# A change to a kernel

A Trainium2 kernel in raw Bass. Each change is traced through the code before it is run; then its result is given, and at the end why.

## The inputs

From the reference program:

~~~python
D_MODEL = 1024
BATCH = 1
SEQ = 256
DEPTH = 2
EPS = 1e-6
SB_HEADS = 8
SB_HEAD_DIM = D_MODEL // 16
SB_WIDTH = SB_HEADS * SB_HEAD_DIM
SB_BLOCK = 128
GLA_HEADS = 4
GLA_DV = D_MODEL // 8
GLA_DK = GLA_DV // 2
GLA_KW = GLA_HEADS * GLA_DK
GLA_VW = GLA_HEADS * GLA_DV
GLA_GATE_RANK = 16
GLA_GATE_NORM = 16.0
GLA_CHUNK = 64
AB_SPLITS = [SB_WIDTH, 2 * SB_WIDTH, 3 * SB_WIDTH,
             3 * SB_WIDTH + GLA_KW, 3 * SB_WIDTH + 2 * GLA_KW,
             3 * SB_WIDTH + 2 * GLA_KW + GLA_VW,
             3 * SB_WIDTH + 2 * GLA_KW + 2 * GLA_VW]
AB_IN = 3 * SB_WIDTH + 2 * GLA_KW + 2 * GLA_VW + GLA_GATE_RANK
AB_MIX = SB_WIDTH + GLA_VW
SGU_WIDTH = 2 * D_MODEL
SGU_GROUPS = 8
SGU_GROUP_DIM = SGU_WIDTH // SGU_GROUPS
SGU_CHUNK = 128
PEER_HEADS = 8
PEER_TOPK = 16
N_KEYS = 128
N_EXPERTS = N_KEYS * N_KEYS
PEER_QDIM = 256
PEER_QHALF = PEER_QDIM // 2
PEER_TOKEN_BLOCK = 128
kernel_name = "hybrid_sb_gla_sgu_peer"
_drawn_inputs = setup_inputs
def setup_inputs(seed: int = 0) -> dict:
    key = jax.random.key(seed)
    ks = jax.random.split(key, 20)
    n_even = (DEPTH + 1) // 2
    n_odd = DEPTH // 2
    nrm = jax.random.normal
    f32 = jnp.float32
    return {
        "x": nrm(ks[0], (BATCH, SEQ, D_MODEL), f32),
        "norm_mix": 1.0 + 0.02 * nrm(ks[1], (DEPTH, D_MODEL), f32),
        "norm_ffn": 1.0 + 0.02 * nrm(ks[2], (DEPTH, D_MODEL), f32),
        "ab_w_in": nrm(ks[3], (n_even, D_MODEL, AB_IN), f32) * D_MODEL ** -0.5,
        "ab_w_alpha2": nrm(ks[4], (n_even, GLA_GATE_RANK, GLA_KW), f32) * GLA_GATE_RANK ** -0.5,
        "ab_b_alpha2": 0.1 * nrm(ks[5], (n_even, GLA_KW), f32),
        "ab_gla_norm": 1.0 + 0.02 * nrm(ks[6], (n_even, GLA_VW), f32),
        "ab_w_out": nrm(ks[7], (n_even, AB_MIX, D_MODEL), f32) * AB_MIX ** -0.5,
        "c_w_in": nrm(ks[8], (n_odd, D_MODEL, 2 * SGU_WIDTH), f32) * D_MODEL ** -0.5,
        "c_v_norm": 1.0 + 0.02 * nrm(ks[9], (n_odd, SGU_WIDTH), f32),
        "c_w_spatial": nrm(ks[10], (n_odd, SGU_GROUPS, SGU_CHUNK, SGU_CHUNK), f32) * SGU_CHUNK ** -0.5,
        "c_b_spatial": 1.0 + 0.02 * nrm(ks[11], (n_odd, SGU_GROUPS, SGU_CHUNK), f32),
        "c_w_out": nrm(ks[12], (n_odd, SGU_WIDTH, D_MODEL), f32) * SGU_WIDTH ** -0.5,
        "peer_w_q": nrm(ks[13], (DEPTH, D_MODEL, PEER_HEADS * PEER_QDIM), f32) * D_MODEL ** -0.5,
        "peer_subkeys": nrm(ks[14], (DEPTH, PEER_HEADS, 2, N_KEYS, PEER_QHALF), f32) * PEER_QHALF ** -0.5,
        "peer_u": nrm(ks[15], (DEPTH, N_EXPERTS, D_MODEL), f32) * D_MODEL ** -0.5,
        "peer_v": nrm(ks[16], (DEPTH, N_EXPERTS, D_MODEL), f32) * PEER_HEADS ** -0.5,
        "final_norm": 1.0 + 0.02 * nrm(ks[17], (D_MODEL,), f32),
    }
def setup_inputs(seed=0):
    import zlib
    import numpy as np
    out = dict(_drawn_inputs(seed))
    spreads = {}
    factors = {}
    for name, (base, spread) in spreads.items():
        noise = np.random.default_rng([zlib.crc32(name.encode()), seed]).standard_normal(out[name].shape)
        drawn = base * np.exp(spread * noise) if base else spread * noise
        out[name] = __import__('jax').numpy.asarray(drawn.astype(out[name].dtype))
    for name, factor in factors.items():
        out[name] = (out[name] * factor).astype(out[name].dtype)
    return out
~~~

## The kernel

This version passes the check below. Parts that the changes do not touch are left out, as marked.

~~~python
import concourse.bass as bass
from concourse import mybir
from collections import namedtuple
from contextlib import ExitStack
P = 128
NBLK = 2
T = P * NBLK
D = 1024
KT = D // P
CH = 512
EPS = 1e-6
SBH, SBD = 8, 64
GH, GDK, GDV, GC = 4, 64, 128, 64
RANK = 16
GATE_NORM = 16.0
SGW, SGG, SGC = 2048, 8, 256
PH, TOPK, NK = 8, 16, 128
NE = PH * TOPK
NEG = -1.0e30
LOWEST = -3.0e38
SLOTS = 10
STEPS = NE
PARTS = 4
PHEADS = PH // PARTS
PQ = 2 * PHEADS
WB = 4
BATCHES = 6
N_CONSTS = 2
N_MASKS = 14
IDENT_MASKS = 2
MIX_COLS, GLA_COLS, ALPHA_COLS, BIAS_COLS = 0, 2 * KT, 2 * KT + GH, 2 * KT + GH + 2
GAIN_COLS = BIAS_COLS + SGG
VNORM_COLS = GAIN_COLS + 3 * KT
N_COLS = VNORM_COLS + SGW // P
LAST_COL = 11
VNORM_COL = 14
def banks_of(kind, args):
    return {"TRANSPOSE": lambda: 2 * len(args[0]), "PROJQK": lambda: 4, "PROJV": lambda: NBLK,
            "RANK": lambda: 1, "ALPHA": lambda: 1, "GQ": lambda: 1, "GK": lambda: 1, "GG": lambda: 1, "GV": lambda: 1,
            "KD": lambda: 2, "GS": lambda: NBLK, "KV": lambda: 2 if args[0] == 0 else 1, "SOUT": lambda: 1,
            "GLAREAD": lambda: 1, "GLAT": lambda: 1,
            "VEC": lambda: 2, "VVEC": lambda: 2,
            "QPROD": lambda: 1, "QDOT": lambda: 1,
            "ZPROJ": lambda: 1, "MIXG": lambda: 1, "MIXT": lambda: 1, "MIXO": lambda: 1,
            }.get(kind, lambda: 0)()
TAKES = {"HTAKE": "TRANSPOSE", "STAKE": "SOUT", "GLATAKE": "GLAT", "QTAKE": "QPROD", "DTAKE": "QDOT", "QMORE": "QPROD", "ZMORE": "ZPROJ", "OMORE": "MIXO",
         "ZTAKE": "ZPROJ", "GTAKE": "MIXG", "TTAKE": "MIXT", "OTAKE": "MIXO"}
PIECES_OF = {"QMORE": 4, "ZMORE": 2, "OMORE": 2}
def first_chunk_holds(layer, m):
    return layer == 0 and m == 0
def chunks_of(kind, args):
    if kind == "QPROD":
        layer, b, m, heads = args
        return int(layer == 1 or (b == 0 and not first_chunk_holds(layer, m)))
    if kind in ("GG", "GV"):
        return int(kind == "GG" and args[0] == 0)
    return {"PROJQK": 2, "PROJV": 1, "GQ": 1, "WOUT": 2, "ZPROJ": 1, "MIXO": 2}.get(kind, 0)
def in_batch(i):
    if i < 2:
        return [(hd, 0, 0) for hd in range(4 * i, 4 * i + 4)]
    return [(hd, kb, 1) for hd in (2 * i - 4, 2 * i - 3) for kb in range(NBLK)]
STICK_BANK = (0, 1, 2, 3, 0, 1)
GAINS = ("ffn0", "ffn1", "final")
ALL = tuple(range(PHEADS))
TILES = 2 * PHEADS
Z_PIECES = 4
O_PIECES = 8
Z_ORDER = ((4, 5, 6, 7, 0, 1, 2, 3), (3, 2, 4, 5, 6, 7, 0, 1))
LOW_ROOMS = ((0, 1), (2, 3))
SCORES_ROOM, Z_HIGH_ROOM, Z_LOW_ROOM = 4, 5, 6
N_ROOMS = 7
TK_PARTS = 6
def gather_with(layer, b, *schedules):
    behind = {}
    for step, stage in (entry for schedule in schedules for entry in schedule):
        behind.setdefault(step, []).append(stage)
    out, at = [("ACC", layer, b)], 0
    for step in range(STEPS):
        if step in behind or step + 1 == STEPS:
            out.append(("GATHER", layer, b, at, step + 1))
            out += behind.get(step, [])
            at = step + 1
    return out
def transposed(norm, *blocks):
    return [("TRANSPOSE", blocks, norm), ("HTAKE", blocks, norm)]
def scored(layer, b, m, heads):
    q = (layer, b, m, heads)
    return [("QPROD", *q)] + [("QMORE", *q, i) for i in range(1, 2 * len(heads))] + [("QTAKE", *q), ("QDOT", *q)]
def projected(at, layer, b, m, gap=2):
    q = (layer, b, m, ALL)
    steps = [int(at + gap * i) for i in range(TILES)]
    done = steps[-1] + 1
    return ([(steps[0], ("QPROD", *q))] + [(steps[i], ("QMORE", *q, i)) for i in range(1, TILES)]
            + [(done, ("QTAKE", *q)), (done + 1, ("QDOT", *q)), (done + 3, ("DTAKE", *q))])
def ranked_now(layer, b, hd):
    out = [("TOPK", layer, b, hd, part) for part in range(TK_PARTS)]
    return out[:4] + [("GEXP", layer, b, hd)] + out[4:]
def ranked(at, layer, b, hd, gap=1):
    out = [(at + gap * part, ("TOPK", layer, b, hd, part)) for part in range(TK_PARTS)]
    return out[:4] + [(at + gap * 4, ("GEXP", layer, b, hd))] + out[4:]
def normed(at, name, b):
    vec = [(at + 1, ("VEC", name, b))] if name in GAINS else []
    return [(at, ("NORM", name, (b,)))] + vec + [(at + 1, ("NMEAN", name, b)), (at + 2, ("NSCALE", name, b))]
def normed_now(name, *blocks):
    return [("NORM", name, blocks)] + [(part, name, b) for b in blocks for part in ("NMEAN", "NSCALE")]
def mixed(at, b, k):
    return [(at, ("MIXG", b, k)), (at + 2, ("GTAKE", b, k)), (at + 3, ("MIXT", b, k)), (at + 5, ("TTAKE", b, k))]
def trunk_for(b, gap, order, between={}):
    out = [(0, ("QKEYS", 1))] if b == 0 else []
    out += [(1, ("ADD", 0, b))] + normed(2, "mix1", b) + [(5, ("TRANSPOSE", (b,), "mix1")), (6, ("HTAKE", (b,), "mix1"))]
    at = 7
    for j in order:
        steps = [int(at + gap * q) for q in range(Z_PIECES)]
        out += [(steps[0], ("ZPROJ", b, j))] + [(steps[q], ("ZMORE", b, j, q)) for q in range(1, Z_PIECES)]
        end = steps[-1]
        at += gap * Z_PIECES
        out += [(end + 1, ("ZTAKE", b, j))]
        if j == 7:
            out += [(end + 2, ("VNORM", b)), (int(at), ("VVEC", b, 0)), (end + 4, ("VMEAN", b)), (end + 5, ("VSCALE", b, 0))]
        elif j < 4:
            if j == 0:
                out += [(int(at), ("VVEC", b, 1)), (int(at) + 1, ("VSCALE", b, 1))]
            if order[0] == 4:
                out += mixed(end, b, j)
            elif j == 0:
                for i, k in enumerate((2, 3, 0)):
                    out += mixed(int(at) + 2 + 2 * i, b, k)
            elif j == 1:
                out += mixed(end + 1, b, j)
        if j in between:
            out += projected(at, 1, *between[j], gap)
            at += gap * TILES
    for n in range(2):
        steps = [int(at + gap * q) for q in range(O_PIECES)]
        out += [(steps[0], ("MIXO", b, n))] + [(steps[q], ("OMORE", b, n, q)) for q in range(1, O_PIECES)]
        at += gap * O_PIECES
        out += [(steps[-1] + 2, ("OTAKE", b, n))]
    at = steps[-1] + 2
    out += normed(at + 1, "ffn1", b) + [(at + 4, ("TRANSPOSE", (b,), "ffn1")), (at + 5, ("HTAKE", (b,), "ffn1"))]
    return sorted(out + projected(at + 5, 1, b, 0, 1.5) + ranked(at + 14, 1, b, 0), key=lambda entry: entry[0])
def ranks_for(b):
    return (ranked(0, 1, b, 1) + projected(1, 1, b, 1, 1.5) + ranked(12, 1, b, 2, 2) + ranked(25, 1, b, 3, 2)
            + ranked(39, 1, b, 4, 2) + ranked(52, 1, b, 5, 2) + ranked(68, 1, b, 6, 2) + ranked(83, 1, b, 7, 2))
def parts_for(b):
    return ranks_for(b) + projected(25, 1, b, 2) + projected(53, 1, b, 3)
def parts_of_layer0():
    out = [(0, ("SOUT", 1)), (1, ("STAKE", 1)), (1, ("GLASTAT", 1)), (2, ("GLAMEAN", 1)), (3, ("GLAOUT", 1)),
           (4, ("GLAT", 1)), (5, ("GLATAKE", 1)), (6, ("SPATIAL",)), (20, ("CAUSAL",))]
    out += [(step, ("OUT", 1, n, q)) for n, steps in enumerate(((2, 3, 6, 7), (4, 5, 8, 9))) for q, step in enumerate(steps)]
    out += ranked(0, 0, 0, 1) + [(10, ("OADD", 1))] + normed(11, "ffn0", 1)
    out += [(15, ("TRANSPOSE", (1,), "ffn0")), (16, ("HTAKE", (1,), "ffn0"))]
    return (out + projected(12, 0, 0, 1, 1) + ranked(20, 0, 0, 2) + projected(17, 0, 1, 1, 3) + ranked(26, 0, 0, 3)
            + projected(27, 0, 0, 2) + projected(35, 0, 1, 2, 4) + ranked(38, 0, 0, 4, 2) + projected(39, 0, 0, 3)
            + ranked(49, 0, 0, 5, 2) + projected(49, 0, 1, 3, 4) + ranked(61, 0, 0, 6, 2) + projected(65, 0, 1, 0, 4)
            + ranked(73, 0, 0, 7, 2) + ranked(85, 0, 1, 0, 2) + ranked(97, 0, 1, 1, 2) + ranked(109, 0, 1, 2, 2)
            + ranked(121, 0, 1, 3))
def rest_of_layer0():
    return ranked(4, 0, 1, 4, 2) + ranked(18, 0, 1, 5, 2) + ranked(32, 0, 1, 6, 2) + ranked(46, 0, 1, 7, 2)
PLAN = ([("COLS",)] + normed_now("mix0", 0) + normed_now("mix0", 1) + transposed("mix0", 0, 1)
        + [("PROJQK",), ("STICKZ", 0), ("STICKZ", 1), ("SOFT", 0), ("SOFTLN", 0), ("LOG", 0), ("SOFT", 1), ("SOFTLN", 1),
           ("LOG", 1), ("PROJV",), ("RANK",), ("QKEYS", 0), ("STICKE", 0), ("ALPHA",), ("STICKE", 1), ("GQ",), ("GK",),
           ("GG", 0), ("KD",), ("GG", 1), ("GS",), ("GV", 0), ("WOUT",), ("SOUT", 0), ("STAKE", 0), ("KV", 0),
           ("OUT", 0, 0, 0), ("OUT", 0, 0, 1), ("GLAREAD", 0), ("OUT", 0, 1, 0), ("OUT", 0, 1, 1),
           ("GLASTAT", 0), ("GLAMEAN", 0), ("GLAOUT", 0), ("GLAT", 0), ("GLATAKE", 0), ("OUT", 0, 0, 2), ("OUT", 0, 0, 3), ("OUT", 0, 1, 2), ("OUT", 0, 1, 3),
           ("VEC", "ffn0", 0), ("STICKZ", 2), ("STICKZ", 3), ("OADD", 0), *normed_now("ffn0", 0),
           ("TRANSPOSE", (0,), "ffn0"), ("HTAKE", (0,), "ffn0")]
        + scored(0, 0, 0, (0,)) + [("DTAKE", 0, 0, 0, (0,)), ("STICKZ", 4), ("STICKZ", 5), ("SOFT", 2, 3, 4, 5)]
        + ranked_now(0, 0, 0)
        + [("SOFTLN", 2, 3, 4, 5), ("GV", 1), ("LOG", 2, 3, 4, 5)] + scored(0, 0, 0, (1,))[:-1]
        + [("STICKE", 2), ("STICKE", 3), ("KV", 1), ("QDOT", 0, 0, 0, (1,)), ("DTAKE", 0, 0, 0, (1,)),
           ("STICKE", 4), ("STICKE", 5), ("GLAREAD", 1)]
        + gather_with(0, 0, parts_of_layer0())
        + gather_with(0, 1, trunk_for(0, 1.9, Z_ORDER[0]), rest_of_layer0())
        + gather_with(1, 0, ranks_for(0), trunk_for(1, 1.6, Z_ORDER[1], {4: (0, 2), 0: (0, 3)}))
        + gather_with(1, 1, [(1, ("ADD", 1, 0))], parts_for(1), normed(14, "final", 0) + [(16, ("STORE", 0))])
        + [("FINISH",)])
IDS_ORDER = {stage[1:]: k for k, stage in enumerate(s for s in PLAN if s[0] == "GEXP")}
Place = namedtuple("Place", "bank chunk x_writes banks")
def walk():
    bank = chunk = x_writes = 0
    banks, chunks = {}, {}
    for kind, *args in PLAN:
        first = (TAKES[kind], *args[:PIECES_OF.get(kind, len(args))]) if kind in TAKES else (kind, *args)
        banks[kind, *args] = banks[first] if kind in TAKES else bank
        if first == (kind, *args):
            shared = kind == "QPROD" and args[0] == 0 and args[1] == 1 and args[2] > 0
            chunks[first] = chunks["QPROD", 0, 0, *args[2:]] if shared else chunk
        yield kind, args, Place(banks[kind, *args], chunks.get(first, chunk), x_writes, banks)
        bank += banks_of(kind, args)
        chunk += chunks_of(kind, args)
        x_writes += kind in ("ADD", "OADD") or (kind == "OTAKE" and args[1] == 1)
def half_uses(kind, args, places):
    if kind == "ZPROJ":
        return (places["ZMORE", *args, 1], places["ZMORE", *args, 3])
    if kind == "MIXO":
        return tuple(places["OMORE", *args, q] for q in (1, 3, 5, 7))
    if kind == "QPROD":
        last = (0, 1, *args[2:]) if args[0] == 0 else args
        done = places["QMORE", *last, TILES - 1] if len(args[3]) == PHEADS else places["QTAKE", *args]
        return (done, done)
    return None
def weight_rooms():
    places = {stage: at for at, stage in enumerate(PLAN)}
    last_mix = [max(places["MIXT", b, k] for k in range(4)) for b in range(NBLK)]
    spans = {SCORES_ROOM: [(places["TOPK", 0, 1, PH - 1, TK_PARTS - 1], places["VEC", "final", 0])]}
    for room in (Z_HIGH_ROOM, Z_LOW_ROOM):
        spans[room] = [(last_mix[0], places["ZTAKE", 1, Z_ORDER[1][0]]), (last_mix[1], len(PLAN))]
    kept = {("ZPROJ", 1, 3): ("ZPROJ", 0, 3), ("ZPROJ", 1, 2): ("ZPROJ", 0, 2), ("QPROD", 1, 1, 3, ALL): ("QPROD", 1, 0, 3, ALL)}
    kept_halves = {("ZPROJ", 0, 3): (0, 1), ("ZPROJ", 0, 2): (0,), ("QPROD", 1, 0, 3, ALL): (0, 1)}
    used_until, fills, pinned, homes = [-1] * N_ROOMS, [0] * N_ROOMS, set(), {}
    rooms, numbers, fresh = [], [], []
    for kind, args, at in walk():
        for i in range(chunks_of(kind, args)):
            name, n = (kind, *args), len(rooms)
            uses = half_uses(kind, args, places)
            place, number, new = [], [], []
            for half in range(2):
                if uses is None:
                    room, wait = 2 * (n % 2) + half, "used"
                    used_until[room] = places["OUT", 1, i, 3] if kind == "WOUT" else places[name]
                elif name in kept and half in kept_halves[kept[name]]:
                    room, wait = homes[kept[name]][half], None
                    pinned.discard(room)
                    used_until[room] = uses[half]
                else:
                    begin, end = places[name], uses[2 * i + half]
                    if kind == "MIXO" and i:
                        begin = places["OMORE", *args, 4]
                    choice = []
                    for r in range(N_ROOMS):
                        free_from, ok = used_until[r], r < SCORES_ROOM
                        for a, z in spans.get(r, ()):
                            if a < begin and end < z:
                                free_from, ok = max(free_from, a), True
                        if ok and free_from < begin and r not in pinned:
                            choice.append((free_from, r))
                    forced = name == ("ZPROJ", 0, 2) and half == 0
                    free_from, room = max(choice, key=lambda c: c[1]) if forced else min(choice)
                    wait = "used" if used_until[room] == free_from else "span"
                    used_until[room] = end
                if wait:
                    fills[room] += 1
                place.append(room)
                number.append(fills[room])
                new.append(wait)
                if half in kept_halves.get(name, ()):
                    pinned.add(room)
            rooms.append(place)
            numbers.append(number)
            fresh.append(new)
            homes[name] = place
    return rooms, numbers, fresh
ROOMS, FILLS, LOADS = weight_rooms()
HALVES = {}
for _stage in PLAN:
    if (_stage[0] == "ZMORE" and _stage[3] == 1) or (_stage[0] == "OMORE" and _stage[3] in (1, 3, 5)):
        HALVES[_stage] = len(HALVES) + 1
BANKS = {}
QUERIES = {}
for _kind, _args, _at in walk():
    BANKS[_kind, *_args] = _at.bank
    if _kind == "QPROD":
        QUERIES[*_args,] = len(QUERIES) % 3
def trunk(nc, x_in, cols, ab_w_in, ab_w_rank, ab_w_alpha2, ab_w_out, c_w_in, c_spatial, c_w_out,
          peer_w_q, peer_keys, peer_uv, out):
    f32, i32, u32 = mybir.dt.float32, mybir.dt.int32, mybir.dt.uint32
    ALU = mybir.AluOpType
    ACT = mybir.ActivationFunctionType
    AX = mybir.AxisListType
    ctx = ExitStack()
    with ctx:
        def sb(name, shape, dt=f32):
            return ctx.enter_context(nc.sbuf_tensor(name, shape, dt))
        def sem(name):
            return ctx.enter_context(nc.semaphore(name))
        x = sb("x", [P, NBLK, D])
        h = sb("h", [P, NBLK, D])
        hT = sb("hT", [P, KT, T])
        mixT = sb("mixT", [P, KT, T])
        weights = sb("weights", [P, 2, KT, CH])
        ring = sb("ring", [P, SLOTS, 2 * D])
        z = sb("z", [P, 2 * SGW])
        scores = sb("scores", [P, 2 * PH * NK])
        scores1 = sb("scores1", [P, 2 * PH * NK])
        stick_masks = sb("stick_masks", [P, 4, P])
        last_decay = sb("last_decay", [P, 2])
        consts = sb("consts", [P, N_COLS])
        keysT = sb("keysT", [P, 2 * PH, NK])
        spatialT = sb("spatialT", [P, SGG, P])
        queries = sb("queries", [P, 3, CH])
        diag = sb("diag", [P, SLOTS, P])
        ident = sb("ident", [P, P])
        digits = sb("digits", [P, TOPK])
        w_alpha = sb("w_alpha", [RANK, GH * GDK])
        w_rank = sb("w_rank", [P, KT, RANK])
        squares = sb("squares", [P, 16])
        roots = sb("roots", [P, 2, 16])
        scale = sb("scale", [P, 16])
        gla_stat = sb("gla_stat", [P, NBLK, 3, GH])
        alphaT = sb("alphaT", [RANK, T])
        top = sb("top", [P, 2, TOPK])
        topi = sb("topi", [P, 2, TOPK], u32)
        topf = sb("topf", [P, 2, TOPK])
# ... lines 304 to 313 left out
        acc = [ctx.enter_context(nc.psum_tensor(f"acc{k}", [P, CH], f32)) for k in range(4)]
        work = [ctx.enter_context(nc.psum_tensor(f"work{k}", [P, CH], f32)) for k in range(WB)]
        def slots(k, n=1):
            return ring[:, :, :].rearrange("p a b -> p (a b)")[:, k * D:(k + n) * D]
# ... lines 318 to 320 left out
        suffix = stick_masks[:, 0:2, :]
        before = stick_masks[:, 2, :]
        beyond = stick_masks[:, 3, :]
        gain_cols = consts[:, MIX_COLS:MIX_COLS + 2 * KT]
        gla_cols = consts[:, GLA_COLS:GLA_COLS + GH]
        b_alpha = consts[:, ALPHA_COLS:ALPHA_COLS + 2]
        b_spatial = consts[:, BIAS_COLS:BIAS_COLS + SGG]
        gain_final = scores1[:, 0:D]
        prob0 = slots(0).rearrange("p (j t) -> p j t", t=P)
        kin = slots(1)[:, 0:2 * T].rearrange("p (j t) -> p j t", t=T)
        kdz = slots(2)[:, 0:768].rearrange("p (c j t) -> p c j t", c=3, j=2)
        resets = slots(2)[:, 768:768 + T]
        gv_chunk = slots(4, 4).rearrange("p (k n) -> p k n", n=CH)
        kz = slots(8, 2).rearrange("p (j t) -> p j t", t=T)
        qT = slots(10).rearrange("p (j t) -> p j t", t=T)
        kd = slots(17)[:, 0:768].rearrange("p (c j t) -> p c j t", c=3, j=2)
        v_g = [slots(k)[:, 0:CH] for k in (3, 19)]
        gg = [slots(3)[:, CH:2 * CH], h[:, 1, CH:2 * CH]]
        prob1 = scores1[:, :].rearrange("p (j k t) -> p j k t", k=NBLK, t=P)
        v_sb = spatialT[:, :, :].rearrange("p a b -> p (a b)").rearrange("p (b n) -> p b n", b=NBLK)
        qz = slots(14).rearrange("p (j t) -> p j t", t=T)
        state = slots(15)[:, 0:768].rearrange("p (c j t) -> p c j t", c=3, j=2)
        scT = slots(16).rearrange("p (b j t) -> p b j t", b=NBLK, j=GH)
        og = [slots(18)[:, 0:CH], h[:, 1, 0:CH]]
        za, t1, la, bc = (scores[:, k * CH:(k + 1) * CH] for k in range(4))
        eb, enb, edec = (z[:, k * CH:(k + 1) * CH] for k in range(3))
        stick = [z[:, 1536 + i * CH:1536 + (i + 1) * CH] for i in range(2)] + [slots(12, 2)[:, i * CH:(i + 1) * CH] for i in range(4)]
        mixT1 = mixT[:, :, :].rearrange("p a b -> p (a b)").rearrange("p (k t) -> p k t", t=P)
        full = [sem(f"bank_full{k}") for k in range(WB)]
        free = [sem(f"bank_free{k}") for k in range(WB)]
        chunk_in = [sem(f"chunk_in{k}") for k in range(N_ROOMS)]
        half_used = sem("half_used")
        first_chunk_in = sem("first_chunk_in")
        out_full = sem("out_full")
        x_in_sem = [sem(f"x_in{b}") for b in range(NBLK)]
        consts_in = sem("consts_in")
        cols_in = sem("cols_in")
        gain_kept = sem("gain_kept")
        spatial_in = sem("spatial_in")
        keys_in = sem("keys_in")
        masks = sem("masks")
        spatial_masked = sem("spatial_masked")
        x_ready = sem("x_ready")
        sq_ready = sem("sq_ready")
        mean_ready = sem("mean_ready")
        root_ready = sem("root_ready")
        h_ready = sem("h_ready")
        act_link = sem("act_link")
        dve_link = sem("dve_link")
        act_out = sem("act_out")
        dve_out = sem("dve_out")
        experts_ready = sem("experts_ready")
        gates_ready = sem("gates_ready")
        gla_in = sem("gla_in")
        scores_masked = sem("scores_masked")
        gla_states = sem("gla_states")
        scores_full = sem("scores_full")
        soft_ready = sem("soft_ready")
        sums_full = sem("sums_full")
        gv_chunk_in = sem("gv_chunk_in")
        log_ready = sem("log_ready")
        exp_ready = sem("exp_ready")
        prob_ready = sem("prob_ready")
        v_ready = sem("v_ready")
        row_in = [sem(f"row_in{k}") for k in range(SLOTS)]
        dots_done = sem("dots_done")
        gate_shifted = sem("gate_shifted")
        gate_exp = sem("gate_exp")
        diag_ready = sem("diag_ready")
        rows_used = sem("rows_used")
        stored = sem("stored")
        first_half_full = sem("first_half_full")
        last_scale = sem("last_scale")
        def await_bank(eng, n):
            eng.wait_ge(full[n % WB], n // WB + 1)
            return work[n % WB]
        def claim_bank(eng, n):
            if n >= WB:
                eng.wait_ge(free[n % WB], n // WB)
            return work[n % WB]
        def await_chunk(eng, n, halves=(0, 1)):
            for half in halves:
                eng.wait_ge(chunk_in[ROOMS[n][half]], 16 * FILLS[n][half])
            return [wide_rooms[ROOMS[n][k // 4]][:, k % 4, :] for k in range(KT)]
        def first_step(layer, b):
            return (2 * layer + b) * STEPS
        def score_rows(layer, b):
            return scores1[:, :] if (layer, b) == (0, 1) else scores[:, :]
        def head_of(tile, b, hd):
            return tile[:, b, hd * TOPK:(hd + 1) * TOPK]
        def halves(bank, n=2):
            return bank[:, :].rearrange("p (j t) -> p j t", j=n)
        uv_rows = peer_uv.rearrange("l e d -> (l e) d")
        block = ctx.enter_context(nc.Block())
        @block.sync
        def _(sp):
            norms = 0
            room_used = {}
            def filled(n):
                return full[n % WB], n // WB + 1
            def load_chunk(n, src, used, block=0):
                for half in range(2):
                    room = ROOMS[n][half]
                    if LOADS[n][half] == "span" and room == SCORES_ROOM:
                        sp.wait_ge(experts_ready, 1 + IDS_ORDER[0, 1, PH - 1])
                    elif LOADS[n][half] == "span":
                        sp.wait_ge(*filled(max(BANKS["MIXT", block, k] for k in range(4))))
                    elif LOADS[n][half] and room in room_used:
                        sp.wait_ge(*room_used[room])
                    if LOADS[n][half]:
                        sp.dma_start(wide_rooms[room], src[:, 4 * half:4 * half + 4, :]).then_inc(chunk_in[room], 16)
                    room_used[room] = used[half]
            for kind, args, at in walk():
                bank, chunk = at.bank, at.chunk
                if kind == "COLS":
                    for b in range(NBLK):
                        sp.dma_start(x[:, b, :], x_in[0, b * P:(b + 1) * P, :]).then_inc(x_in_sem[b], 16)
                    sp.dma_start(consts[:, :], cols).then_inc(cols_in, 16)
                elif kind == "NORM":
                    norms += len(args[1])
                elif kind == "PROJQK":
                    for j in range(2):
                        load_chunk(chunk + j, ab_w_in[j], 2 * [filled(bank + 2 * j + 1)])
                    sp.dma_start(w_rank[:, :, :], ab_w_rank).then_inc(consts_in, 16)
                elif kind == "PROJV":
                    load_chunk(chunk, ab_w_in[2], 2 * [filled(bank + 1)])
                elif kind == "GQ":
                    load_chunk(chunk, ab_w_in[3], 2 * [filled(BANKS["GK",])])
                    for k in range(2):
                        sp.dma_start(gv_chunk[:, k * KT // 2:(k + 1) * KT // 2, :], ab_w_in[4][:, k * KT // 2:(k + 1) * KT // 2, :]).then_inc(gv_chunk_in, 16)
                elif kind == "GG" and args[0] == 0:
                    load_chunk(chunk, ab_w_in[5], 2 * [filled(BANKS["GG", 1])])
                elif kind == "WOUT":
                    for n in range(2):
                        load_chunk(chunk + n, ab_w_out[n], 2 * [(out_full, 3 + n)])
                elif kind == "GLAREAD" and args[0] == 0:
                    sp.wait_ge(*filled(bank))
                    sp.wait_ge(gla_states, 2)
                    sp.wait_ge(prob_ready, 2)
                    sp.dma_start(first_chunk, peer_w_q[0, 0]).then_inc(first_chunk_in, 16)
                elif kind == "SPATIAL":
                    sp.wait_ge(*filled(BANKS["SOUT", 1]))
                    sp.dma_start(spatialT[:, :, :], c_spatial).then_inc(spatial_in, 16)
                elif kind == "QKEYS":
                    if args[0]:
                        sp.wait_ge(*filled(BANKS["QDOT", 0, 1, 0, ALL]))
                    sp.dma_start(keysT[:, :, :], peer_keys[args[0]]).then_inc(keys_in, 16)
                elif kind == "QPROD" and not first_chunk_holds(args[0], args[2]):
                    layer, b, m, heads = args
                    if layer == 1:
                        load_chunk(chunk, peer_w_q[layer, m], 2 * [filled(bank)], b)
                    elif b == 0:
                        load_chunk(chunk, peer_w_q[layer, m], 2 * [filled(BANKS["QPROD", layer, 1, m, heads])])
                elif kind == "ZPROJ":
                    load_chunk(chunk, c_w_in[args[1]], [(half_used, HALVES["ZMORE", *args, 1]), filled(bank)])
                elif kind == "MIXO":
                    b, n = args
                    done = [(half_used, HALVES["OMORE", b, n, q]) for q in (1, 3, 5)] + [filled(bank)]
                    for i in range(2):
                        load_chunk(chunk + i, c_w_out[1 - i if b else i, n], done[2 * i:2 * i + 2], b)
                elif kind == "FINISH":
                    sp.wait_ge(h_ready, norms + 1)
                    sp.dma_start(out[0, (NBLK - 1) * P:, CH:D], h[:, NBLK - 1, CH:D]).then_inc(stored, 16)
                elif kind == "STORE":
                    sp.wait_ge(h_ready, norms)
                    sp.dma_start(out[0, args[0] * P:(args[0] + 1) * P, :], h[:, args[0], :]).then_inc(stored, 16)
            sp.wait_ge(stored, 16 * (NBLK + 1))
        @block.gpsimd
        def _(pool):
            made = [0]
            def after(ins):
                made[0] += 1
                ins.then_inc(masks, 1)
            after(pool.memset(ident[:, :], 0.0))
            pool.wait_ge(masks, 1)
            after(pool.affine_select(out=ident[:, :], in_=ident[:, :], compare_op=ALU.not_equal, fill=1.0,
                                     base=0, pattern=[[-1, P]], channel_multiplier=1))
            assert made[0] == IDENT_MASKS
            for tile, value in ((suffix, -1.0), (before, 1.0), (beyond, 0.0), (resets, 1.0)):
                after(pool.memset(tile, value))
            for tile in (kz, qz, kdz):
                after(pool.memset(tile, 0.0))
            pool.wait_ge(masks, made[0])
            after(pool.affine_select(out=suffix[:, 0, :], in_=suffix[:, 0, :], compare_op=ALU.is_ge, fill=0.0,
                                     base=0, pattern=[[-1, P]], channel_multiplier=1))
            after(pool.affine_select(out=before, in_=before, compare_op=ALU.is_gt, fill=0.0, base=0,
                                     pattern=[[1, P]], channel_multiplier=-1))
            after(pool.affine_select(out=beyond, in_=beyond, compare_op=ALU.is_gt, fill=NEG, base=0,
                                     pattern=[[1, P]], channel_multiplier=-1))
            after(pool.affine_select(out=resets[:, :].rearrange("p (c t) -> p c t", t=GC),
                                     in_=resets[:, :].rearrange("p (c t) -> p c t", t=GC),
                                     compare_op=ALU.not_equal, fill=0.0, base=0,
                                     pattern=[[0, T // GC], [1, GC]], channel_multiplier=0))
            after(pool.iota(digits[:, :], pattern=[[1, TOPK]], base=0, channel_multiplier=0,
                            allow_small_or_imprecise_dtypes=True))
            assert made[0] == N_MASKS
            for kind, args, at in walk():
                bank, chunk = at.bank, at.chunk
                if kind == "CAUSAL":
                    pool.wait_ge(spatial_in, 16)
                    pool.affine_select(out=spatialT[:, :, :], in_=spatialT[:, :, :], compare_op=ALU.is_ge, fill=0.0, base=0,
                                       pattern=[[0, SGG], [1, P]], channel_multiplier=-1).then_inc(spatial_masked, 1)
                elif kind == "GS":
                    for b in range(NBLK):
                        n = bank + b
                        pool.wait_ge(free[n % WB], n // WB + 1)
                        pool.affine_select(out=scT[:, b], in_=scT[:, b], compare_op=ALU.is_ge, fill=0.0, base=0,
                                           pattern=[[0, GH], [1, P]], channel_multiplier=-1).then_inc(scores_masked, 1)
                        pool.wait_ge(scores_masked, 2 * b + 1)
                        pool.memset(scT[0:GC, b, :, GC:P], 0.0).then_inc(scores_masked, 1)
                elif kind == "GATHER":
                    layer, b, i0, i1 = args
                    for step in range(i0, i1):
                        t = first_step(layer, b) + step
                        pool.wait_ge(experts_ready, 1 + IDS_ORDER[layer, b, step // TOPK])
                        if t == 2:
                            n = BANKS["GV", 1]
                            pool.wait_ge(full[n % WB], n // WB + 1)
                        elif t == 4:
                            pool.wait_ge(scores_full, BATCHES)
                        elif t == 6:
                            pool.wait_ge(sums_full, BATCHES)
                        elif t == 7:
                            n = BANKS["GLAREAD", 1]
                            pool.wait_ge(full[n % WB], n // WB + 1)
                        if t >= SLOTS:
                            pool.wait_ge(rows_used, t - SLOTS + 1)
                        pool.indirect_dma_start(
                            ring[:, t % SLOTS, :], None, uv_rows,
                            bass.IndirectOffsetOnAxis(ap=experts[:, b, step:step + 1], axis=0))\
                            .then_inc(row_in[t % SLOTS], 16)
        @block.scalar
        def _(act):
            links = [0]
            seen = {"dve": 0, "norm": 0, "root": 0}
            def link(ins):
                links[0] += 1
                ins.then_inc(act_link, 1)
                act.wait_ge(act_link, links[0])
            def await_dve():
                seen["dve"] += 1
                act.wait_ge(dve_out, seen["dve"])
            def norm(b, x_writes):
                k = seen["norm"]
                seen["norm"] += 1
                if k < NBLK:
                    act.wait_ge(x_in_sem[b], 16)
                else:
                    act.wait_ge(x_ready, x_writes)
                nc.scalar.activation(h[:, b, :], x[:, b, :], ACT.Square,
                                     accum_out=squares[:, k:k + 1]).then_inc(sq_ready, 1)
            def norm_root():
                k = seen["root"]
                seen["root"] += 1
                act.wait_ge(mean_ready, k + 1)
                nc.scalar.activation(roots[:, 1, k:k + 1], roots[:, 0, k:k + 1], ACT.Sqrt).then_inc(root_ready, 1)
            def take_hT(n, b):
                for half in range(2):
                    w = await_bank(act, n + half)
                    nc.scalar.activation(hT[:, half * 4:half * 4 + 4, b * P:(b + 1) * P], halves(w, 4), ACT.Copy)\
                        .then_inc(free[(n + half) % WB], 1)
            act.dma_start(w_alpha[:, :], ab_w_alpha2).then_inc(consts_in, 16)
            def stick_soft(batches):
                for i in batches:
                    act.wait_ge(scores_full, i + 1)
                    last = nc.scalar.activation(stick[i], acc[STICK_BANK[i]][:, :], ACT.Abs)
                link(last)
                for i in batches:
                    last = nc.scalar.activation(stick[i], stick[i], ACT.Exp, scale=-1.0)
                link(last)
            def stick_ln(batches):
                for i in batches:
                    nc.scalar.activation(stick[i], stick[i], ACT.Ln, bias=1.0).then_inc(soft_ready, 1)
            def stick_prob(i):
                act.wait_ge(exp_ready, i + 1)
                w = acc[STICK_BANK[i]]
                if i < 2:
                    dst = prob0[:, 4 * i:4 * i + 4, :].rearrange("p j t -> p (j t)")
                else:
                    dst = prob1[:, 2 * i - 4:2 * i - 2].rearrange("p j k t -> p (j k t)")
                nc.scalar.activation(dst, w[:, :], ACT.Exp).then_inc(prob_ready, 1)
            for kind, args, at in walk():
                bank, chunk = at.bank, at.chunk
                if kind == "COLS":
                    act.wait_ge(masks, IDENT_MASKS)
                    nc.scalar.activation(roots[:, 1, VNORM_COL - 1:VNORM_COL], ident[:, 0:1], ACT.Sqrt)
                elif kind == "PROJQK":
                    for j in range(2):
                        w = await_bank(act, bank + j)
                        nc.scalar.activation(qT[:, 2 * j:2 * j + 2, :], halves(w), ACT.Copy, scale=SBD ** -0.5)\
                            .then_inc(free[(bank + j) % WB], 1)
# ... lines 612 to 751 left out
        def _(dve):
# ... lines 753 to 755 left out
            def link(ins):
                links[0] += 1
                ins.then_inc(dve_link, 1)
                dve.wait_ge(dve_link, links[0])
            def await_act():
                seen["act"] += 1
                dve.wait_ge(act_out, seen["act"])
            def norm_mean():
                k = seen["norm"]
                seen["norm"] += 1
                dve.wait_ge(sq_ready, k + 1)
                nc.vector.tensor_scalar(roots[:, 0, k:k + 1], squares[:, k:k + 1], 1.0 / D, EPS, ALU.mult, ALU.add)\
                    .then_inc(mean_ready, 1)
            def norm_scale(b, name):
# ... lines 770 to 779 left out
                else:
                    n = BANKS["VEC", name, b]
                    for half in range(2):
                        w = await_bank(dve, n + half)
# ... lines 784 to 791 left out
            def take_keys(n0):
                dve.wait_ge(masks, N_MASKS)
                w = halves(await_bank(dve, n0))
                for j in range(2):
                    for r in range(2):
                        rows = slice(64 * r, 64 * r + 64)
                        last = nc.vector.tensor_copy(kz[rows, 2 * j + r, :], w[rows, j, :])
                last.then_inc(free[n0 % WB], 1)
# ... lines 800 to 811 left out
            def gla_take(n, dst):
                w = await_bank(dve, n)
                link(nc.vector.tensor_copy(dst, w[:, :]))
                dve.sem_inc(free[n % WB], 1)
            def gla_silu(n, b):
                await_act()
                link(nc.vector.tensor_tensor(gg[b], gg[b], work[n % WB][:, :], ALU.mult))
                dve.sem_inc(free[n % WB], 1)
# ... lines 820 to 850 left out
            def gla_mean(b):
                await_act()
                nc.vector.tensor_scalar(gla_stat[:, b, 1, :], gla_stat[:, b, 0, :], 1.0 / GDV, EPS, ALU.mult, ALU.add)\
                    .then_inc(dve_out, 1)
            def gla_norm(n, b):
                await_act()
                link(nc.vector.reciprocal(gla_stat[:, b, 1, :], gla_stat[:, b, 2, :]))
                w = work[n % WB]
                for hd in range(GH):
                    cols = slice(hd * GDV, (hd + 1) * GDV)
                    last = nc.vector.scalar_tensor_tensor(og[b][:, cols], w[:, cols], gla_stat[:, b, 1, hd:hd + 1],
                                                          gg[b][:, cols], ALU.mult, ALU.mult)
                last.then_inc(free[n % WB], 1)
            def stick_log(i):
                dve.wait_ge(soft_ready, i + 1)
                w, s = acc[STICK_BANK[i]], stick[i]
                shape = [P, 4, P] if i < 2 else [P, 2, P]
                own = s.rearrange("p (j t) -> p j t", t=P) if i < 2 else s.rearrange("p (j k t) -> p j k t", k=2, t=P)[:, :, 1, :]
                last = nc.vector.scalar_tensor_tensor(s, w[:, :], 0.0, s, ALU.max, ALU.add)
                link(last)
                nc.vector.tensor_tensor(own, own, before.unsqueeze(1).to_broadcast(shape), ALU.mult).then_inc(log_ready, 1)
            def stick_mask(i):
                dve.wait_ge(sums_full, i + 1)
                w = acc[STICK_BANK[i]]
                shape = [P, 4, P] if i < 2 else [P, 2, P]
                own = halves(w, 4) if i < 2 else w[:, :].rearrange("p (j k t) -> p j k t", k=2, t=P)[:, :, 1, :]
                nc.vector.tensor_tensor(own, own, beyond.unsqueeze(1).to_broadcast(shape), ALU.add).then_inc(exp_ready, 1)
            def top_first(values, out_v, out_i, rows):
                for k in range(rows):
                    last = nc.vector.max(out_v[:, k, 0:8], values[:, k, :])
                link(last)
                for k in range(rows):
                    nc.vector.max_index(out_i[:, k, 0:8], out_v[:, k, 0:8], values[:, k, :])
                for k in range(rows):
                    last = nc.vector.match_replace(values[:, k, :], out_v[:, k, 0:8], values[:, k, :], LOWEST)
                link(last)
            def top_second(values, out_v, out_i, rows):
                for k in range(rows):
                    last = nc.vector.max(out_v[:, k, 8:16], values[:, k, :])
                link(last)
                for k in range(rows):
                    last = nc.vector.max_index(out_i[:, k, 8:16], out_v[:, k, 8:16], values[:, k, :])
                link(last)
            def pair_sums(rows):
                shape = [P, TOPK, TOPK]
                link(nc.vector.tensor_tensor(rows.rearrange("p (a c) -> p a c", a=TOPK),
                                             top[:, 0, :].unsqueeze(2).to_broadcast(shape),
                                             top[:, 1, :].unsqueeze(1).to_broadcast(shape), ALU.add))
            def ranks():
                nc.vector.tensor_scalar(digit[:, 0, :], where[:, :], 4, None, ALU.logical_shift_right)
                nc.vector.tensor_scalar(digit[:, 1, :], where[:, :], 15, None, ALU.bitwise_and)
                link(nc.vector.tensor_copy(topf[:, :, :], topi[:, :, :]))
                link(nc.vector.tensor_copy(digitf[:, :, :], digit[:, :, :]))
            def pick(rows, q):
                hot = rows.rearrange("p (n a) -> p n a", a=TOPK)
                shape = [P, TOPK, TOPK]
                link(nc.vector.tensor_tensor(hot, digitf[:, q, :].unsqueeze(2).to_broadcast(shape),
                                             digits[:, :].unsqueeze(1).to_broadcast(shape), ALU.is_equal))
                link(nc.vector.tensor_tensor(hot, hot, topf[:, q, :].unsqueeze(1).to_broadcast(shape), ALU.mult))
                link(nc.vector.tensor_reduce(picked[:, q, :], hot, AX.X, ALU.add))
            def expert_ids(layer, b, hd):
                link(nc.vector.tensor_scalar(picked[:, 0, :], picked[:, 0, :], float(NK), float(layer * NK * NK),
                                             ALU.mult, ALU.add))
                nc.vector.tensor_tensor(head_of(experts, b, hd), picked[:, 0, :], picked[:, 1, :], ALU.add)\
                    .then_inc(experts_ready, 1)
            def gate_shift(b, hd):
                nc.vector.tensor_tensor(head_of(gates, b, hd), best[:, :], best[:, 0:1].to_broadcast([P, TOPK]),
                                        ALU.subtract).then_inc(gate_shifted, 1)
            def gate_norm(layer, b, hd):
                g = head_of(gates, b, hd)
                dve.wait_ge(gate_exp, 1 + IDS_ORDER[layer, b, hd])
                link(nc.vector.tensor_reduce(gsum[:, 0:1], g, AX.X, ALU.add))
                link(nc.vector.reciprocal(gsum[:, 1:2], gsum[:, 0:1]))
                link(nc.vector.tensor_tensor(g, g, gsum[:, 1:2].to_broadcast([P, TOPK]), ALU.mult))
            for kind, args, at in walk():
# ... lines 926 to 1039 left out
                elif kind == "VSCALE":
                    b, half = args
                    k = VNORM_COL + b
                    if half == 0:
                        await_act()
                        link(nc.vector.reciprocal(scale[:, k:k + 1], roots[:, 1, k:k + 1]))
                    n = BANKS["VVEC", b, half]
                    for i in range(2):
                        w = await_bank(dve, n + i)
# ... lines 1049 to 1074 left out
        def _(pe):
            seen = {"norm": 0}
            def transpose(dst, src):
                return nc.tensor.matmul(dst, src, ident[:, :], is_transpose=True, start=True, stop=True)
            def make_hT(n, b):
                seen["norm"] += 1
                pe.wait_ge(h_ready, seen["norm"])
                for half in range(2):
                    w = claim_bank(pe, n + half)
                    for c in range(4):
                        k = half * 4 + c
                        last = transpose(w[:, c * P:(c + 1) * P], h[:, b, k * P:(k + 1) * P])
                    last.then_inc(full[(n + half) % WB], 1)
            def fill_transposed(n, src):
                w = claim_bank(pe, n)
                for c in range(4):
                    last = transpose(w[:, c * P:(c + 1) * P], src[:, c * P:(c + 1) * P])
                last.then_inc(full[n % WB], 1)
            def spread(n0, col):
                pe.wait_ge(cols_in, 16)
                for n in range(2):
                    w = claim_bank(pe, n0 + n)
                    for i in range(4):
                        at = col + 4 * n + i
                        last = nc.tensor.matmul(w[:, i * P:(i + 1) * P], consts[:, at:at + 1].to_broadcast([P, P]),
                                                ident[:, :], start=True, stop=True)
                    last.then_inc(full[(n0 + n) % WB], 1)
            def own_copies(n, count):
                for k in range(n, n + count):
                    pe.wait_ge(free[k % WB], k // WB + 1)
# ... lines 1105 to 1140 left out
            def sgu_out(n, chunk, b, q=0):
                i = q * 2 // O_PIECES
                kh = 1 - i if b else i
                for k in (2 * kh, 2 * kh + 1):
                    own_copies(BANKS["MIXT", b, k], 1)
                each = 2 * KT // O_PIECES
                wt = await_chunk(pe, chunk + i, (each * q % KT // 4,))
# ... lines 1148 to 1155 left out
            def gate_input(n):
                w = claim_bank(pe, n)
                pe.wait_ge(consts_in, 16 * N_CONSTS)
                for k in range(KT):
                    last = nc.tensor.matmul(w[0:RANK, 0:T], w_rank[:, k, :], hT[:, k, :], start=(k == 0), stop=(k == KT - 1))
                last.then_inc(full[n % WB], 1)
            def gate_logits(n):
                w = claim_bank(pe, n)
                for j in range(2):
                    last = nc.tensor.matmul(w[:, j * T:(j + 1) * T], w_alpha[:, j * P:(j + 1) * P], alphaT[:, :],
                                            start=True, stop=True)
                last.then_inc(full[n % WB], 1)
            def gla_keys(n0):
                pe.wait_ge(gla_in, 1)
                for k in range(2):
                    w = claim_bank(pe, n0 + k)
                    pairs = [(c, j) for c in ((0, 1) if k == 0 else (2,)) for j in range(2)]
                    for at, (c, j) in enumerate(pairs):
                        last = transpose(w[:, at * P:(at + 1) * P], kdz[:, c, j, :])
                    last.then_inc(full[(n0 + k) % WB], 1)
            def gla_sums(n0, chunks):
                for n, c in enumerate(chunks, n0):
                    w = claim_bank(pe, n)
                    for j in range(2):
                        last = nc.tensor.matmul(w[:, j * T:(j + 1) * T], kd[:, c, j, :],
                                                v_g[c // 2][:, j * T:(j + 1) * T], start=True, stop=True)
                    last.then_inc(full[n % WB], 1)
            def gla_scores(n0):
                for b in range(NBLK):
                    w = claim_bank(pe, n0 + b)
                    for hd in range(GH):
                        last = nc.tensor.matmul(w[:, hd * P:(hd + 1) * P], kin[:, hd // 2, b * P:(b + 1) * P],
                                                qz[:, hd, b * P:(b + 1) * P], start=True, stop=True)
                    last.then_inc(full[(n0 + b) % WB], 1)
            def gla_values(n, b):
                w = claim_bank(pe, n)
                for k in range(KT):
                    if k % (KT // 2) == 0:
                        pe.wait_ge(gv_chunk_in, 16 * (2 * k // KT + 1))
                    last = nc.tensor.matmul(w[:, :], hT[:, k, b * P:(b + 1) * P], gv_chunk[:, k, :],
                                            start=(k == 0), stop=(k == KT - 1))
                last.then_inc(full[n % WB], 1)
# ... lines 1198 to 1244 left out
            for kind, args, at in walk():
# ... lines 1246 to 1275 left out
                elif kind == "KV":
                    own_copies(at.banks["KD",], 2)
                    own_copies(BANKS["GV", args[0]], 1)
                    gla_sums(bank, (0, 1) if args[0] == 0 else (2,))
                elif kind == "SOUT":
# ... lines 1281 to 1283 left out
                elif kind == "GLAREAD":
                    own_copies(BANKS["GV", args[0]], 1)
                    gla_out(bank, args[0])
                elif kind == "GLAT":
# ... lines 1288 to 1290 left out
                elif kind == "OUT":
                    b, n, q = args
                    own_copies(BANKS["GLAT" if q >= 2 else "SOUT", b], 1)
                    wt = await_chunk(pe, at.chunk - 2 + n, (q // 2,))
                    for k in range(q * KT // 4, (q + 1) * KT // 4):
# ... lines 1296 to 1306 left out
                elif kind == "QMORE":
                    query_tile(bank, chunk, *args)
                elif kind == "QDOT":
                    layer, b, m, heads = args
                    pe.wait_ge(keys_in, 16 * (layer + 1))
                    own_copies(BANKS["QPROD", *args], 1)
                    w = claim_bank(pe, bank)
                    for t in range(2 * len(heads)):
# ... lines 1315 to 1364 left out
def kernel(**inputs):
# ... lines 1366 to 1369 left out
    def chunks(w):
        k, n = w.shape
        return w.reshape(k // D, KT, P, n // CH, CH).transpose(0, 3, 2, 1, 4)
# ... lines 1373 to 1393 left out
    for name, a in laid.items():
        a = _np.ascontiguousarray(a)
        arrays[f"in_{name}"] = a
        args.append(nc.dram_tensor(f"in_{name}", a.shape, _mybir.dt.from_np(a.dtype), kind="ExternalInput").ap())
    out = nc.dram_tensor("out", (1, T, D), _mybir.dt.float32, kind="ExternalOutput").ap()
# ... lines 1399 to 1402 left out
~~~

## The check

Each version is built for the chip and then run in the instruction-level simulator with its race detector on. The run must end, and the outputs must be finite and agree with the reference within bounds. A version can fail by a data race, a semaphore race, a deadlock, NaN or inf, wrong values, a read of memory that it has not written, or a refusal by the build. The simulator fills memory that was never written with NaN and refuses most reads of bytes that still belong to an earlier tile. The race detector takes semaphore waits and drains, with what follows from them, as order. Queue order serves between TensorE's matmuls and transposes, except in the row-tile case below; on another engine it does not order a compute instruction's write after an earlier compute instruction's read, whatever the distance. It also counts as data races, when nothing orders them, two engines on one PSUM bank and 32-partition quadrant, reads included; two matmuls from different row tiles of one tiling mode into one bank and quadrant; and two Pool instructions in which different Q7 cores both read or both write the same 16 partitions, the cores being counted from each operand's start partition. A wait on an engine's compute instruction covers its earlier compute instructions. Most reads of SBUF or PSUM bytes last written under another tensor's name are refused, padding included.

## Change 1, to the kernel above

~~~diff
--- before.py
+++ after.py
@@ -149,13 +149,14 @@
     out += [(step, ("OUT", 1, n, q)) for n, steps in enumerate(((2, 3, 6, 7), (4, 5, 8, 9))) for q, step in enumerate(steps)]
     out += ranked(0, 0, 0, 1) + [(10, ("OADD", 1))] + normed(11, "ffn0", 1)
     out += [(15, ("TRANSPOSE", (1,), "ffn0")), (16, ("HTAKE", (1,), "ffn0"))]
-    return (out + projected(12, 0, 0, 1, 1) + ranked(20, 0, 0, 2) + projected(17, 0, 1, 1, 3) + ranked(26, 0, 0, 3)
-            + projected(27, 0, 0, 2) + projected(35, 0, 1, 2, 4) + ranked(38, 0, 0, 4, 2) + projected(39, 0, 0, 3)
-            + ranked(49, 0, 0, 5, 2) + projected(49, 0, 1, 3, 4) + ranked(61, 0, 0, 6, 2) + projected(65, 0, 1, 0, 4)
-            + ranked(73, 0, 0, 7, 2) + ranked(85, 0, 1, 0, 2) + ranked(97, 0, 1, 1, 2) + ranked(109, 0, 1, 2, 2)
-            + ranked(121, 0, 1, 3))
+    return (out + projected(12, 0, 0, 1, 1) + ranked(20, 0, 0, 2) + ranked(26, 0, 0, 3)
+            + projected(27, 0, 0, 2) + ranked(38, 0, 0, 4, 2) + projected(38, 0, 1, 1, 5) + ranked(50, 0, 0, 5, 2)
+            + projected(56, 0, 1, 2, 3) + projected(68, 0, 0, 3, 1.5) + ranked(77, 0, 0, 6) + projected(76, 0, 1, 0, 4)
+            + ranked(85, 0, 0, 7, 2) + projected(91, 0, 1, 3, 4) + ranked(97, 0, 1, 0, 2) + ranked(108, 0, 1, 1, 2)
+            + ranked(120, 0, 1, 2))
 def rest_of_layer0():
-    return ranked(4, 0, 1, 4, 2) + ranked(18, 0, 1, 5, 2) + ranked(32, 0, 1, 6, 2) + ranked(46, 0, 1, 7, 2)
+    return (ranked(2, 0, 1, 3, 2) + ranked(14, 0, 1, 4, 2) + ranked(26, 0, 1, 5, 2) + ranked(37, 0, 1, 6, 2)
+            + ranked(48, 0, 1, 7, 2))
 PLAN = ([("COLS",)] + normed_now("mix0", 0) + normed_now("mix0", 1) + transposed("mix0", 0, 1)
         + [("PROJQK",), ("STICKZ", 0), ("STICKZ", 1), ("SOFT", 0), ("SOFTLN", 0), ("LOG", 0), ("SOFT", 1), ("SOFTLN", 1),
            ("LOG", 1), ("PROJV",), ("RANK",), ("QKEYS", 0), ("STICKE", 0), ("ALPHA",), ("STICKE", 1), ("GQ",), ("GK",),
@@ -463,7 +464,7 @@
                     sp.dma_start(spatialT[:, :, :], c_spatial).then_inc(spatial_in, 16)
                 elif kind == "QKEYS":
                     if args[0]:
-                        sp.wait_ge(*filled(BANKS["QDOT", 0, 1, 0, ALL]))
+                        sp.wait_ge(*filled(BANKS["QDOT", 0, 1, 3, ALL]))
                     sp.dma_start(keysT[:, :, :], peer_keys[args[0]]).then_inc(keys_in, 16)
                 elif kind == "QPROD" and not first_chunk_holds(args[0], args[2]):
                     layer, b, m, heads = args
~~~

### Trace

1. The diff, hunk by hunk.
   - `parts_of_layer0`: new steps for `projected` and `ranked`. It touches work banks, `queries` slots, `weights` rooms, `scores`/`scores1`, and the `experts`/`gates` order. (0,1,3)'s ranking leaves this function.
   - `rest_of_layer0`: ranks heads 3 to 7 of block 1 at 2, 14, 26, 37, 48.
   - `QKEYS` with `args[0]` = 1: sync waits on `full` of the bank of QDOT (0,1,3) instead of (0,1,0), before overwriting `keysT`.

2. Is any stage dropped? `gather_with` emits only steps 0..127. `ranked` ends at at + 5·gap: `ranked(120, 0, 1, 2)` has hd = 2 and the default gap 1, so it ends at 125. The others in the changed lines are 20–25, 26–31, 38–48, 50–60, 77–82, 85–95, 97–107, 108–118, then 2–12, 14–24, 26–36, 37–47, 48–58. Every head appears once: block 0 heads 2..7, block 1 heads 0..7. No two windows overlap, so the shared `top`, `topi`, `digit` and `picked` serve one head at a time. `IDS_ORDER` counts GEXP in that same order, so `experts_ready` values match.

3. Projections, TILES = 4, with QTAKE at last + 1, QDOT at + 2 and DTAKE at + 4:
   - (0,0,1): 12,13,14,15; DTAKE 19; head 2 at 20.
   - (0,0,2): 27,29,31,33; DTAKE 37; head 4 at 38.
   - (0,1,1): 38,43,48,53; DTAKE 57; head 2 at 120.
   - (0,1,2): 56,59,62,65; DTAKE 69; head 4 in the next gather.
   - (0,0,3): 68,69,71,72; DTAKE 76; head 6 at 77.
   - (0,1,0): 76,80,84,88; DTAKE 92; head 0 at 97.
   - (0,1,3): 91,95,99,103; QDOT 105; DTAKE 107; head 6 in the next gather.

   Every ranking follows its scores in the plan.

4. Are ids late enough to stall the gather forever? Block 0 needs head 4 at 64 (done 48), head 5 at 80 (60), head 6 at 96 (82) and head 7 at 112 (95). Block 1 starts with heads 0, 1, 2 done; head 3 is needed at 48 (done 12), 4 at 64 (24), 5 at 80 (36), 6 at 96 (47), 7 at 112 (58). `rows_used` only limits the Pool queue to ten rows ahead. No cycle follows.

5. Work banks, four in rotation. At 12 VEC takes v and v+1, QPROD v+2; TRANSPOSE at 15 takes v+3 and v+4, after NSCALE at 13; QDOT at 17 takes v+5, again after NSCALE. That stretch is as before. Later, QPROD (0,1,2) takes a, its QDOT a+1 at 67, QPROD (0,0,3) a+2 at 68, its QDOT a+3 at 74, QPROD (0,1,0) a+4 at 76. Bank a was released by QTAKE at 66. At most two are outstanding, so `claim_bank` is always met by an earlier stage. The total bank count is unchanged, so later bank numbers keep their values.

6. `QUERIES` is the QPROD index modulo 3. The order is now (0,0,1)=2, (0,0,2)=0, (0,1,1)=1, (0,1,2)=2, (0,0,3)=0, (0,1,0)=1, (0,1,3)=2. Slot 0's QDOT at 35 precedes the filling of bank (0,0,3) at 72 on TensorE. Slot 1's is 55 against 88, slot 2's 67 against 103. Matmuls complete in program order by the Trainium skill's TensorE matmul page, so the QTAKE that waits on that `full` comes after the old read. `query_tile` is partly unseen; nothing printed suggests another slot rule.

7. The shared weight chunk. `walk` takes `chunks["QPROD", 0, 0, m]` for (0,1,m), which must already exist: 12 before 38, 27 before 56, 68 before 91. It does.

8. Rooms in layer 0. WOUT leaves rooms 2,3 free at step 7 and 0,1 at 9. m=1 begins at 12: rooms 2,3 until 53. m=2 begins at 27: rooms 0,1 until 65. m=3 begins at 68: min picks 2,3 (53), until 103. Its load waits on `filled(BANKS["QPROD",0,1,1])`, met by the QMORE at 53, before PE needs the chunk. Rooms 0,1 still end before 2,3, as before (47 and 61), so the trunk starts from the same ordering.

9. Could moving TOPK (0,1,7,5) from 56 to 58 change later rooms? That stage opens the SCORES_ROOM span. ZPROJ in trunk 0 begins at 7,14,22,29,37,45,52,60. Following min and the one forced max: ZPROJ (0,2) gets room 3 (pinned) and room 0 until ZMORE 3 at int(58.3)=58; ZPROJ (0,3) gets rooms 1 and 2, pinned. MIXO (0,0) begins at 67 with candidates 0 and 4. Before, room 4 was freer (56). Now both are at 58, and the trunk schedule is passed first, so ZMORE precedes TOPK and room 0 wins. The allocation does change: half 0 goes to room 0, half 1 to room 4.

10. Is that swap safe? Room 0 waits for ZPROJ (0,2)'s `full`; room 4 is a "span" load and waits `experts_ready` for head 7, raised by expert_ids. TOPK 5 at 58 is before 67, so neither wait can block PE forever. Chunk 1 begins at OMORE 4 (75): rooms 5 and 6, free after MIXT at 68. MIXO (0,1) at 83: rooms 0 (69) and 4 (73), with `half_used` counts from the matching OMORE stages; chunk 1 takes 5,6.

11. Could the swap later put the kept QPROD (1,0,3) in `scores1`, which `gain_final` overwrites? QPROD (1,0,0) begins at 103: half 0 takes room 0 (84), half 1 room 4 (88). Both end at the same QMORE, 107. Before, the two rooms were exchanged but ended at that same place, with equal fill counts. From there `used_until` is identical to the old state, so all later rooms, pins and FILLS are the old ones. The suspicion closes.

12. `keysT`. The last layer-0 QDOT is now (0,1,3) at 105, after (0,1,0) at 90. The old wait would have let the keys DMA overwrite under a read; the changed line covers every earlier QDOT through TensorE order. It is issued at step 0 of the next gather, with its target already in the PE stream, and layer 1's QDOT waits `keys_in` 32. No cycle.

13. Other lifetimes. Block 0's `hT` is read until 72 and block 1's until 103; the next TRANSPOSE is at 5 of the next gather. `scores1` is first written at DTAKE 57, later than the old 30, so `prob1`'s readers (SOUT 1 at 0) have more distance. `first_chunk` is read until 88; its address and the DTAKE and TOPK waits are in left-out lines. Trunk writes begin only in the following gather.

14. Weighing. The riskiest new access is the `keysT` reload against the later QDOT (0,1,3), closed by `filled(BANKS["QDOT", 0, 1, 3, ALL])`; next is the room 0/4 exchange, closed by per-room waits and the state becoming equal at QPROD (1,0,0). No fault is found in the printed lines; the forecast is a pass, with remaining doubt in the unseen take and ranking waits.

Verdict before the run: it passes the check (chance of passing: 89 in 100).

### Result

The version passed the check. It also gave the right result on a Trainium2 chip.

## Why change 1 passed

A near version failed with a data race:

~~~text
RaceCondition: Single-core race (core 0)
READ(keysT) without proper synchronization with prior op WRITE(keysT) that updates keys_in to 32, but this READ only waited on keys_in >= 16. The prior op is SDMA packets on HWDGE queue of SP (qSPDynamicHW) engines 0,1,2,3,4,5,6,7,8,9,10,11,12,13,14,15 (#29 on engine 0).
Prior Instruction I-102 :  SP DMACopy wait:S[bank_full2]>=14 out=[dt.float32@keysT_set:[[2048, 128], [1, 2048]]] in=[dt.float32@in_peer_keys_set+262144:[[2048, 128], [1, 2048]]] queue=qSPDynamicHW mode=Copy oob_is_err=True cce_op=AluOpType.bypass single_packet=False ant_dge_precooked=True  update:S[keys_in]+=16
[cut]
~~~

From that version to this one:

~~~diff
--- before.py
+++ after.py
@@ -465,5 +465,5 @@
                 elif kind == "QKEYS":
                     if args[0]:
-                        sp.wait_ge(*filled(BANKS["QDOT", 0, 1, 0, ALL]))
+                        sp.wait_ge(*filled(BANKS["QDOT", 0, 1, 3, ALL]))
                     sp.dma_start(keysT[:, :, :], peer_keys[args[0]]).then_inc(keys_in, 16)
                 elif kind == "QPROD" and not first_chunk_holds(args[0], args[2]):
~~~

The riskiest place is the reload of `keysT`. Sync overwrites it with layer 1's keys at `("QKEYS", 1)`, step 0 of block 1's gather, while layer 0's `QDOT` stages still need the old keys.

The old schedule ran block 1's m = 0 projection last: its `QDOT` came at step 79 and that of m = 3 at 63. The new one puts `projected(76, 0, 1, 0, 4)` with its `QDOT` at 90, and `projected(91, 0, 1, 3, 4)` with its `QDOT` at 105. The line `sp.wait_ge(*filled(BANKS["QDOT", 0, 1, 3, ALL]))` makes the DMA wait for that last reader. Earlier `QDOT` reads are covered because matmuls complete in program order, as the Trainium skill's TensorE matmul page says.

The near version kept m = 0 in that wait. Its message names the DMA with `wait:S[bank_full2]>=14`, which raises `keys_in` to 32, and a read of `keysT` that waited only for `keys_in >= 16`. That is a layer 0 `QDOT`, since `16 * (layer + 1)` is 16 there; likely (0, 1, 3), the only one planned after (0, 1, 0). The deciding rule is in the check and the message: nothing orders that read with the overwrite.

The trace in hindsight. The forecast was right. Step 12 decided it: the last layer 0 `QDOT` is at 105, after the one at 90, and the old wait would let the DMA overwrite under a read. The near run confirms this. The recount agrees for the projection steps, the `queries` slots 2, 0, 1, 2, 0, 1, 2, and the room 0 and 4 exchange, which ends with both rooms used until 107. Steps 6 and 13 rest partly on left-out lines: `query_tile`, the address of `first_chunk`, and the take and ranking waits. The pass settles those doubts for the checker, and the chip gave the right result.

To carry over. When a schedule change reorders the readers of a buffer that a DMA later overwrites, recompute which reader is last. Then check that the DMA's wait covers that reader, not only the one that was last before.
